# A change to a kernel

A Trainium2 kernel in raw Bass. Each change is traced through the code before it is run; then its result is given, and at the end why.

## The inputs

From the reference program:

~~~python
D_MODEL = 1024
BATCH = 1
SEQ = 128
DEPTH = 2
DEC_BATCH = 1
DEC_SEQ = 512
PAST_LEN = 128
F32 = jnp.float32
EPS = 1e-6
GRID_W = 64
N_EVEN = (DEPTH + 1) // 2
N_ODD = DEPTH // 2
MOD_CHUNKS = 6
H_A = 8
NOPE_DIM = 64
ROPE_DIM = 32
QK_DIM = NOPE_DIM + ROPE_DIM
V_DIM = 64
Q_RANK = 256
KV_RANK = 128
ROPE_BASE = 10000.0
ROPE_PAIRS_PER_AXIS = ROPE_DIM // 4
Q_BLOCK = 128
CONV_CH = D_MODEL // 2
CONV_W = 31
A_IN = Q_RANK + KV_RANK + ROPE_DIM + 2 * CONV_CH
A_OUT = H_A * V_DIM + CONV_CH
H_C = 8
DK = D_MODEL // H_C
DV = D_MODEL // H_C
SHORT_CONV = 3
CHUNK = 64
QKV_DIM = 2 * H_C * DK + H_C * DV
C_IN = QKV_DIM + H_C * DV + 4 * H_C
N_GROUPS = 4
EXPERTS_PER_GROUP = 4
N_EXPERTS = N_GROUPS * EXPERTS_PER_GROUP
TOP_K = 2
D_EXPERT = 256
kernel_name = 'hybrid_mla_conformer_deltanet_hmoe_diffusion_step'
~~~

The reference program's inputs, by name, type and shape:

~~~text
x_prompt: float32 [1, 128, 1024]
x_sample: float32 [1, 512, 1024]
cache_ckv: float32 [1, 1, 128, 128]
cache_krope: float32 [1, 1, 128, 32]
state_fwd: float32 [1, 1, 8, 128, 128]
state_bwd: float32 [1, 1, 8, 128, 128]
c: float32 [1, 1024]
c_ctx: float32 [1024]
w_mod: float32 [2, 1024, 6144]
b_mod: float32 [2, 6144]
g_norm1: float32 [2, 1024]
g_norm2: float32 [2, 1024]
a_w_in: float32 [1, 1024, 1440]
a_g_q_lat: float32 [1, 256]
a_w_uq: float32 [1, 256, 768]
a_g_qn: float32 [1, 96]
a_g_kv_lat: float32 [1, 128]
a_w_uk: float32 [1, 128, 512]
a_w_uv: float32 [1, 128, 512]
a_g_kn: float32 [1, 96]
a_conv_w: float32 [1, 31, 512]
a_conv_b: float32 [1, 512]
a_ln_g: float32 [1, 512]
a_ln_b: float32 [1, 512]
a_w_out: float32 [1, 1024, 1024]
c_w_in: float32 [1, 1024, 4128]
c_conv_w: float32 [1, 3, 3072]
c_a_log: float32 [1, 2, 8]
c_dt_bias: float32 [1, 2, 8]
c_g_onorm: float32 [1, 128]
c_w_out: float32 [1, 1024, 1024]
m_w_gr: float32 [2, 1024, 4]
m_b_gr: float32 [2, 4]
m_w_er: float32 [2, 1024, 16]
m_b_er: float32 [2, 16]
m_w_gate: float32 [2, 16, 1024, 256]
m_w_up: float32 [2, 16, 1024, 256]
m_w_down: float32 [2, 16, 256, 1024]
~~~

## The kernel

This version passes the check below. Parts that the changes do not touch are left out, as marked.

~~~python
# ... lines 1 to 4 stand in the diff
F32 = mybir.dt.float32
I32 = mybir.dt.int32
ALU = mybir.AluOpType
ACT = mybir.ActivationFunctionType
AX = mybir.AxisListType
P = 128
D = 1024
KC = D // P
NT = 5
T = NT * P
SEQ, DEC = 128, 512
EPS = 1e-6
H, NOPE, ROPE, VD = 8, 64, 32, 64
QK = NOPE + ROPE
QR, KVR = 256, 128
LAT = QR + KVR + ROPE
CW, CC = 31, 4
PADC = CW // 2
UPAD = PADC + SEQ + PADC + DEC + PADC
CONV = SEQ + PADC + DEC
KVT = NT + 1
DK = 128
QKV = 3 * H * DK
SC = 3
CPAD = 1 + SEQ + 1 + DEC + 1
CV = SEQ + 1 + DEC
# ... lines 31 to 33 left out
DE = 256
# ... lines 35 to 40 left out
def const_fields():
# ... lines 42 to 51 left out
    f["eye32"] = (r % 32 == j)
# ... lines 53 to 76 left out
CONST_W = [("ident", P), ("tri_f", P), ("tri_b", P), ("ones", P), ("before", P),
           ("mask", 5 * 32), ("eye32", 32), ("cos", 64), ("sin", 64), ("extra_no", XTRA * NE), ("expert", NE), ("row_id", 2 * NT), ("prefer", 4), ("pad_row", 2 * LT),
# ... lines 79 to 84 left out
def build_program(nc, I, O):
    with ExitStack() as ctx:
# ... lines 87 to 102 left out
        def S(name):
            name = again.get(name, (name, 0))[0]
            if name not in sems:
                sems[name] = ctx.enter_context(nc.semaphore(name))
            return sems[name]
        def count_wait(eng, name, n):
            eng.wait_ge(S(name), n + again.get(name, (name, 0))[1])
# ... lines 110 to 121 left out
        psum = ctx.enter_context(nc.psum_tensor("psum", [P, 8 * 512], F32))
# ... lines 123 to 134 left out
        def C(name, *dims):
            o, w = CONST_AT[name]
            return view(consts, o, *(dims or (w,)))
# ... lines 138 to 140 left out
        def bank(b, n=512, off=0):
            return psum[:, b * 512 + off:b * 512 + off + n]
        def rep(ap, n, axis):
            a = ap.unsqueeze(axis)
            shape = list(a.shape)
            shape[axis] = n
            return a.to_broadcast(shape)
# ... lines 148 to 151 left out
        ident = C("ident")
# ... lines 153 to 236 left out
        def block_rows(pe, w, out, k0, k1):
            for k in range(k0, k1):
                for j in range(4):
                    c0 = (k - k0) * 512 + j * P
                    m = pe.matmul(out[32 * j:32 * j + 2, :], cond[:, k, :], w[:, c0:c0 + P], start=(k == 0), stop=(k == KC - 1))
# ... lines 242 to 317 left out
        def norm0_act(act):
# ... lines 319 to 321 left out
            act.activation(rstd, ss, ACT.Sqrt, scale=1.0 / D, bias=C("eps")).then_inc(S("norm_rms"), 1)
# ... lines 323 to 419 left out
        def in0_pe(pe):
# ... lines 421 to 431 left out
            for fc in range(CC):
# ... lines 433 to 437 left out
                for o, n, dst in ((SEQ, DEC, (bank(b), bank(b + 1))), (0, SEQ, (bank(b + 2, P), bank(b + 2, P, P)))):
                    for s, out in ((2, dst[0]), (1, dst[1])):
                        for k in range(KC):
                            c0 = k * 512 + fc * P
                            m = pe.matmul(out, ring[:, s, c0:c0 + P], hT[:, k, o:o + n], start=(k == 0), stop=(k == KC - 1))
# ... lines 443 to 459 left out
            for t in range(NT):
# ... lines 461 to 463 left out
                for half in range(2):
                    for k in range(2):
                        c0 = k * H * QK + half * 384
                        m = pe.matmul(bank(b + half, 384), cqT[:, k, tok(t)], ring[:, 0, c0:c0 + 384],
# ... lines 468 to 497 left out
        def in0_act(act):
# ... lines 499 to 511 left out
            for j in range(2):
                act.wait_ge(S("in0_latT"), j + 1)
                act.mul(cqT[:, j, :], psum[:, j * 1024:j * 1024 + T], PRM("g_q_lat")[:, j:j + 1]).then_inc(S("in0_latT_ev"), 1)
# ... lines 515 to 551 left out
        def taps(dve, channels, n):
            for _ in range(n):
# ... lines 554 to 556 left out
                fc = next((f for f in open_ if f not in unflushed), None)
# ... lines 558 to 575 left out
        def in0_dve(dve):
# ... lines 577 to 622 left out
            for raw, rs, gain, n, t0 in ((qraw, ssq, "g_qn", NT, 1), (kraw, ssk, "g_kn", KVT, 2)):
# ... lines 624 to 630 left out
                cs, sn = rep(C("cos", 4, 16), H, 2), rep(C("sin", 4, 16), H, 2)
# ... lines 632 to 671 left out
        def attn0_pe(pe):
# ... lines 673 to 691 left out
            def values(u):
                qt, h = u // H, u % H
                k0, nk = keys_of(u)
                pe.wait_ge(S("at_pt"), u + 1)
                if h == 0 and qt >= 1:
                    pe.wait_ge(S("at_o"), qt)
                for j in range(nk):
                    m = pe.matmul(bank(6, VD, h * VD), PTs[u % 2][:, tok(j)], vall[:, k0 + j, h * VD:(h + 1) * VD],
                                  start=(j == 0), stop=(j == nk - 1))
                m.then_inc(S("at_pv"), 1)
# ... lines 702 to 711 left out
            for u in range(UNITS):
# ... lines 713 to 725 left out
                values(u)
# ... lines 727 to 830 left out
        def out_pe(pe, l, lhs):
            o = 2 * l + 1
            def project(n):
                nb, t = n // NT, n % NT
                if t == 0:
                    pe.wait_ge(S(f"out{l}_w{nb}"), 16)
                if n >= 4:
                    pe.wait_ge(S("out_ev"), l * (2 * NT) + n - 3)
                for k in range(KC):
                    m = pe.matmul(bank(n % 4), lhs[:, k, tok(t)], ring[:, OUT_SLOT[l][nb], k * 512:(k + 1) * 512],
                                  start=(k == 0), stop=(k == KC - 1))
                m.then_inc(S("out_mm"), 1)
# ... lines 843 to 858 left out
            for n in range(2 * NT):
                project(n)
# ... lines 861 to 970 left out
        def route_pe(pe, l):
            pe.wait_ge(S("rt_by_dve"), l * 5 + 2)
            pe.matmul(bank(5, (NT + 1) * NE), C("before"), MS.rearrange("p t e -> p (t e)"), start=True, stop=False)
            for d in range(1, NT + 1):
                n = NT + 1 - d
                m = pe.matmul(bank(5, n * NE, d * NE), C("ones"), MS[:, 0:n, :].rearrange("p t e -> p (t e)"), start=False, stop=(d == NT))
# ... lines 977 to 986 left out
        def route_dve(dve, l):
# ... lines 988 to 991 left out
            def first_max(val, onehot_of):
# ... lines 993 to 996 left out
                dve.tensor_tensor(tmp, tmp, rep(C("prefer"), NGR, 1), ALU.mult)
# ... lines 998 to 1040 left out
            dve.tensor_tensor(te(PX), bank(5, (NT + 1) * NE), C("is_count"), ALU.subtract)
            dve.drain()
            dve.tensor_tensor(ends, rep(te(PX), NT - 1, 2), rep(C("tile_ends"), (NT + 1) * NE, 1), ALU.is_ge)
# ... lines 1044 to 1046 left out
            dve.tensor_tensor_scan(cum, C("ones")[:, 0:NE], Q[:, NT, :], 0.0, ALU.mult, ALU.add)
            dve.tensor_scalar(over, Q[:, 0:NT, :], 1.0, None, ALU.min)
            dve.scalar_tensor_tensor(out=te(V[:, 1]), in0=te(Q[:, 0:NT, :]), scalar=-float(P), in1=te(PX[:, 0:NT, :]), op0=ALU.mult, op1=ALU.add)
            dve.tensor_tensor(V[:, 0], Q[:, 0:NT, :], rep(C("expert"), NT, 1), ALU.add)
# ... lines 1051 to 1053 left out
            dve.scalar_tensor_tensor(out=skip, in0=skip, scalar=float(NE - 1), in1=C("expert"), op0=ALU.add, op1=ALU.subtract)
# ... lines 1055 to 1064 left out
            dve.tensor_tensor(LBx[:, :, 2, :], rep(C("list_no"), 2 * NT, 1), rep(RT[:, 0, :], LT, 2), ALU.is_equal)
            dve.tensor_tensor(onehot[:, 0:NT, :], rep(C("iota"), NT, 1), rep(RT[:, 1, 0:NT], P, 2), ALU.is_equal)
            dve.drain()
            dve.tensor_tensor(LBx[:, :, 0, :], LBx[:, :, 2, :], rep(C("row_id"), LT, 2), ALU.mult)
            for k in range(2):
                m = dve.tensor_tensor(LBx[:, k * NT:(k + 1) * NT, 1, :], LBx[:, k * NT:(k + 1) * NT, 2, :], rep(C("row_id")[:, 0:NT], LT, 2), ALU.mult)
            m.then_inc(S("rt_by_dve"), 1)
            dve.tensor_tensor(onehot[:, NT:2 * NT, :], rep(C("iota"), NT, 1), rep(RT[:, 1, NT:2 * NT], P, 2), ALU.is_equal).then_inc(S("rt_by_dve"), 1)
            dve.tensor_tensor(le, C("extra_no", XTRA, NE), rep(cum, XTRA, 1), ALU.is_ge)
# ... lines 1074 to 1084 left out
            dve.tensor_tensor(idxf, rep(free, 2, 1), C("pad_row", 2, LT), ALU.mult)
# ... lines 1086 to 1089 left out
        GU = 2 * DE
# ... lines 1091 to 1196 left out
        def moe_pe(pe, l):
# ... lines 1198 to 1206 left out
            def gate_up(s, q):
                for half in range(2):
                    for f in range(2):
                        for k in range(KC):
                            c0 = k * GU + half * DE + f * P
                            m = pe.matmul(bank((2, 4)[half] + (1, 3)[half] * q, P, f * P), gu_slot[s][:, c0:c0 + P], xgT[:, q, k, :],
                                          start=(k == 0), stop=(k == KC - 1))
                    m.then_inc(S(f"moe{l}_{('gate', 'gu')[half]}_mm"), 1)
# ... lines 1215 to 1290 left out
        def comb_weigh(act, l, t):
            count_wait(act, f"cb_y{t}", 32 * (l + 1))
            act.mul(y1[:, t, :], y1[:, t, :], wk[:, 0, t:t + 1]).then_inc(S("cb_w1"), 1)
# ... lines 1294 to 1301 left out
        def comb0_act(act):
            def square(t):
# ... lines 1304 to 1306 left out
                act.activation(rstd[:, t:t + 1], ss[:, t:t + 1], ACT.Sqrt, scale=1.0 / D, bias=C("eps")).then_inc(S("norm_rms"), 1)
# ... lines 1308 to 1344 left out
        beta = view(small, G0 + 160, NT, 2, H)
# ... lines 1346 to 1354 left out
        dec = view(small, G0 + 720, NT, 2, H)
# ... lines 1356 to 1359 left out
        def heads_sp(sp):
# ... lines 1361 to 1383 left out
            for h in range(H):
                if h + 1 < H:
                    decay_rows(h + 1)
                if h >= 1:
                    count_wait(sp, "hd_sv", 10 * h)
# ... lines 1389 to 1406 left out
        def gates_pe(pe):
# ... lines 1408 to 1414 left out
            for t in range(NT):
                for d in range(2):
                    pe.matmul(bank(1, H, (t * 2 + d) * H), C("tri_b" if d else "tri_f"), gg[:, t, d, :], start=True, stop=True)
            m = pe.matmul(bank(2, NT * 2 * H), C("ones"), gg.rearrange("p t d h -> p (t d h)"), start=True, stop=True)
# ... lines 1419 to 1422 left out
        def gates_act(act):
# ... lines 1424 to 1427 left out
            act.activation(beta.rearrange("p t d h -> p t (d h)"), gts[:, :, 0:16], ACT.Exp, scale=-1.0).then_inc(S("g1_by_act"), 1)
# ... lines 1429 to 1435 left out
            act.activation(dec, dec, ACT.Exp).then_inc(S("g1_by_act"), 1)
# ... lines 1437 to 1439 left out
        def gates_dve(dve):
# ... lines 1441 to 1449 left out
            dve.tensor_scalar(beta, beta, 1.0, None, ALU.add)
            dve.drain()
            dve.reciprocal(beta, beta)
# ... lines 1453 to 1460 left out
            dve.tensor_tensor(dec, glast, gc, ALU.subtract).then_inc(S("g1_by_dve"), 1)
            for src, dst in ((beta, betam), (gc, gcm)):
# ... lines 1463 to 1467 left out
            dve.tensor_tensor(dec, dec, beta, ALU.mult)
# ... lines 1469 to 1473 left out
        vt = [at(B1 + 2560 + 640 * i, NT, DK) for i in range(2)]
        AT = [at(B1 + 3840 + 1280 * i, 10, P) for i in range(2)]
        NTm = at(B1 + 6400, 10, P)
        TTc = at(B1 + 7680, 10, 32)
        UUc = at(B1 + 8000, 10, 32)
        PPc = at(B1 + 8320, 10, 32)
        neg = at(B1 + 8640, 10, 32)
        UU = at(B1 + 8960, 10, P)
# ... lines 1482 to 1484 left out
        RR = view(ring[:, 2, :], 1792, 2, P)
        vn = view(ring[:, 2, :], 2048, 2, P)
        vs = view(ring[:, 2, :], 2304, 2, P)
        sqk = view(ring[:, 2, :], 2560, NT, P)
        cp = view(modN_flat, 0, 3, CPAD)
        kf = view(modN_flat, 3 * CPAD, CV)
        vf = view(modN_flat, 3 * CPAD + CV, CV)
        qf = [view(modN_flat, 3 * CPAD + 2 * CV, CV), view(hbuf_flat, 10 * P, CV)]
        gcrow = view(hbuf_flat, 0, 10 * P)
        qsq = view(junk, P, CV)
        ssk1 = view(small, 40, NT)
        rk = view(small, 45, NT)
        rq = [view(small, 50 + NT * i, NT) for i in range(2)]
        egr = [view(small, 60 + 2 * NT * i, NT, 2) for i in range(2)]
        eps_col = view(small, 80, 1)
        cols = lambda t: (0 if t == 0 else CV - DEC + (t - 1) * P)
        zs0 = [at(B1 + o, 512) for o in (6400, 6912, 7680, 8192, 3840)]
        zs1 = at(B1, NT, 512)
        MAT = {(t, d): 5 * d + (4 if t == 0 else t - 1) for t in range(NT) for d in range(2)}
        JOB = (1, 0, 2)
        STEPS = [[(0, 0), (0, 1)]] + [[(1 + i, 0), (NT - 1 - i, 1)] for i in range(NT - 1)]
        LAST = len(STEPS) - 1
        g3 = lambda ap, n: ap.rearrange("p (a b) -> p a b", a=n)
        QD = lambda q: slice(32 * q, 32 * q + 32)
        IN = [slice(0, 64), slice(64, 128)]
        OUT = [slice(64, 128), slice(0, 64)]
        pair = lambda g, b: (2 * b + 1 - g, 2 * b + g)
# ... lines 1512 to 1517 stand in the diff
                for c in range(c0, c1):
                    u, k = c // KC, c % KC
                    j, half, un = JOB[u // 2], u % 2, 6 * n + u
                    if c == 0:
                        count_wait(pe, f"hd_w{s}", 48 * (n // 2 + 1))
                    if k == 0 and un >= 2:
                        count_wait(pe, "hd_cp", un - 1)
                    o, w = ((0, 3 * P), (3 * P, 2 * P))[half]
                    c0k = (k * 3 + j) * P
                    m = pe.matmul(bank(un % 2, w), ring[:, s, c0k:c0k + P], hT[:, k, o:o + w], start=(k == 0), stop=(k == KC - 1))
                    if k == KC - 1:
                        m.then_inc(S("hd_pj"), 1)
            def project_z(c0, c1):
                for c in range(c0, min(c1, NT * KC)):
                    t, k = c // KC, c % KC
                    if c == 0:
                        pe.wait_ge(S("z1_w0"), 16)
                        count_wait(pe, "hd_cp", 6 * H)
                    if k == 0 and t >= 2:
                        pe.wait_ge(S("z1_ev"), t - 1)
                    m = pe.matmul(bank(t % 2), hT[:, k, tok(t)], ring[:, 0, k * 512:(k + 1) * 512], start=(k == 0), stop=(k == KC - 1))
                    if k == KC - 1:
                        m.then_inc(S("z1_mm"), 1)
            def tile_bank(t):
                return bank(3, P) if t == 0 else bank(2, P, (t - 1) * P)
            def k_to_tokens(n):
                count_wait(pe, "hd_silu", 3 * n + 1)
                if n >= 1:
                    count_wait(pe, "hd_v", n)
                for t in range(NT):
                    m = pe.transpose(tile_bank(t), kf[:, cols(t):cols(t) + P], ident)
                m.then_inc(S("hd_kT"), 1)
            def kn_to_features(n):
                count_wait(pe, "hd_kn", n + 1)
                for t in range(NT):
                    m = pe.transpose(tile_bank(t), kn[n % 2][:, t, :], ident)
                m.then_inc(S("hd_tkn"), 1)
            def key_products(n):
                count_wait(pe, "hd_knT", n + 1)
                for t in range(NT):
                    m = pe.matmul(tile_bank(t), knT[n % 2][:, t, :], knT[n % 2][:, t, :], start=True, stop=True)
                m.then_inc(S("hd_kk"), 1)
# ... lines 1560 to 1568 stand in the diff
            def v_to_tokens(n):
                count_wait(pe, "hd_silu", 3 * n + 3)
                count_wait(pe, "hd_at", n + 1)
                for t in range(NT):
                    m = pe.transpose(tile_bank(t), vf[:, cols(t):cols(t) + P], ident)
                m.then_inc(S("hd_vT"), 1)
            def blocks(g, b, lhs, rhs):
                for i in range(5):
# ... lines 1577 to 1583 stand in the diff
                for lev in range(1, 5):
# ... lines 1585 to 1595 stand in the diff
                        for b in range(2):
# ... lines 1597 to 1602 stand in the diff
                    for i in range(5):
                        m = pe.matmul(bank(6 + g, 32, 32 * i)[QD(o), :], UUc[QD(o), 5 * g + i, :], PPc[QD(o), 5 * g + i, :], start=True, stop=True)
                    m.then_inc(S("hd_tp"), 1)
                    for i in range(5):
                        for b in range(2):
                            o, n = pair(g, b)
# ... lines 1609 to 1620 stand in the diff
                    if g == 0:
                        count_wait(pe, "hd_p", 11 * h + 11)
                    else:
                        count_wait(pe, "hd_own", 5 * h + 4)
                    for i in range(5):
                        m = pe.matmul(bank(4 + g, 64, 64 * i)[IN[g], :], PP6[OUT[g], i, :], UU[OUT[g], 5 * g + i, OUT[g]], start=True, stop=True)
                    m.then_inc(S("hd_ut"), 1)
            def keys_on_state(h, si):
                for c, (t, d) in enumerate(STEPS[si]):
                    if si == 1:
                        count_wait(pe, f"hd_st{c}", 16 * (h + 1))
                    else:
                        count_wait(pe, "hd_state", 6 * h + 2 * (si - 2) + c + 1)
                    pe.matmul(bank(xb(c), P), knT[h % 2][:, t, :], St[:, c, :], start=True, stop=True).then_inc(S("hd_ks"), 1)
            def solve(h, si):
# ... lines 1636 to 1642 stand in the diff
                    count_wait(pe, "hd_o", 10 * h + 2 * (si - 1) + c + 1)
                    pe.matmul(bank(yb_(c), P, 2 * P), qf[h % 2][:, cols(t):cols(t) + P], St[:, c, :], start=True, stop=True)
            def values(h, si):
                for c, (t, d) in enumerate(STEPS[si]):
                    count_wait(pe, "hd_vn", 18 * h + 4 * si + ((2 if si < LAST else 1) * (c + 1)))
                    m = pe.matmul(bank(yb_(c), P), AT[h % 2][:, MAT[(t, d)], :], vn[:, c, :], start=True, stop=True)
# ... lines 1649 to 1708 stand in the diff
                j, half, un = JOB[u // 2], u % 2, 6 * n + u
                count_wait(act, "hd_pj", un + 1)
                if n == 0:
                    count_wait(act, "hd_zero", 2)
                else:
                    count_wait(act, "hd_conv", 3 * (n - 1) + u // 2 + 1)
                b = bank(un % 2)
                if half == 0:
                    act.copy(cp[:, j, 1:1 + SEQ], b[:, 0:P])
                    act.copy(cp[:, j, 2 + SEQ:2 + SEQ + 2 * P], b[:, P:3 * P]).then_inc(S("hd_cp"), 1)
                else:
                    act.copy(cp[:, j, 2 + SEQ + 2 * P:2 + SEQ + DEC], b[:, 0:2 * P]).then_inc(S("hd_cp"), 1)
            def take_z(t):
                act.wait_ge(S("z1_mm"), t + 1)
                act.activation(zs0[t], bank(t % 2), ACT.Silu).then_inc(S("z1_ev"), 1)
            def silu(n, order, buf):
                count_wait(act, "hd_conv", 3 * n + order + 1)
                act.activation(buf, buf, ACT.Silu).then_inc(S("hd_silu"), 1)
# ... lines 1727 to 1732 stand in the diff
                        if m0 <= m < m1:
                            act.activation(AT[n % 2][:, m, :], gcrow[:, m * P:(m + 1) * P], ACT.Abs, scale=-1.0, bias=gc[:, t, d, n:n + 1])
            def decays(n):
                act.drain()
                act.activation(AT[n % 2], AT[n % 2], ACT.Exp, scale=-1.0).then_inc(S("hd_d"), 1)
            def key_norms(n):
                count_wait(act, "hd_kT", n + 1)
                for t in range(NT):
                    src = bank(3, P) if t == 0 else bank(2, P, (t - 1) * P)
                    act.activation(sqk[:, t, :], src, ACT.Square, accum_out=ssk1[:, t:t + 1])
                act.drain()
                act.activation(rk, ssk1, ACT.Sqrt, bias=eps_col).then_inc(S("hd_rk"), 1)
            def key_features(n):
                count_wait(act, "hd_tkn", n + 1)
                act.copy(knT[n % 2][:, 1:NT, :], g3(bank(2), 4))
                act.copy(knT[n % 2][:, 0, :], bank(3, P)).then_inc(S("hd_knT"), 1)
            def query_squares(n):
                count_wait(act, "hd_silu", 3 * n + 2)
                act.activation(qsq, qf[n % 2], ACT.Square).then_inc(S("hd_sq"), 1)
# ... lines 1752 to 1754 left out
            def value_tokens(n):
                count_wait(act, "hd_vT", n + 1)
                act.copy(vt[n % 2][:, 1:NT, :], g3(bank(2), 4))
                act.copy(vt[n % 2][:, 0, :], bank(3, P)).then_inc(S("hd_v"), 1)
            def diagonal_blocks(h):
                count_wait(act, "hd_nt", h + 1)
                for q in range(4):
                    m = act.activation(neg[QD(q), :, :], NTm[QD(q), :, QD(q)], ACT.Copy, scale=-1.0)
                m.then_inc(S("hd_own"), 1)
            def inverse_blocks(h):
                count_wait(act, "hd_t", 10 * h + 10)
                for q in range(4):
                    m = act.copy(TTp[QD(q), :, QD(q % 2)], TTc[QD(q), of(q // 2), :])
                m.then_inc(S("hd_own"), 1)
                for q in range(4):
                    m = act.copy(UU[QD(q), :, QD(q)], UUc[QD(q), :, :])
                m.then_inc(S("hd_own"), 1)
                query_norms(h)
                count_wait(act, "hd_nt_t", 12 * h + 12)
                act.copy(PP6[OUT[1], :, :], g3(bank(7, 320)[OUT[1], :], 5)).then_inc(S("hd_own"), 1)
                value_tokens(h)
                count_wait(act, "hd_ut", 4 * h + 4)
                act.activation(UU[IN[1], of(1), OUT[1]], g3(bank(5, 320)[IN[1], :], 5), ACT.Copy, scale=-1.0).then_inc(S("hd_own"), 1)
# ... lines 1778 to 1828 stand in the diff
                    take_unit(n, 5)
                    silu(n, 1, qf[n % 2])
                    query_squares(n)
            take_z(NT - 1)
            barrier(act, "act", "heads1")
        def heads_dve(dve):
            def conv(n, order, j, buf, taps=range(SC)):
                ch = j * H + n
                w = [PRM("sconv_w")[:, ch * SC + k:ch * SC + k + 1] for k in range(SC)]
                for k in taps:
                    if k == 0:
                        count_wait(dve, "hd_cp", 6 * n + 2 * order + 2)
                        m = dve.tensor_scalar(buf, cp[:, j, 0:CV], w[0], None, ALU.mult)
                    else:
                        dve.drain()
                        m = dve.scalar_tensor_tensor(out=buf, in0=cp[:, j, k:k + CV], scalar=w[k], in1=buf, op0=ALU.mult, op1=ALU.add)
                    if k == SC - 1:
                        m.then_inc(S("hd_conv"), 1)
            def normal_keys(n):
                count_wait(dve, "hd_rk", n + 1)
                dve.reciprocal(rk, rk)
                dve.drain()
                dve.tensor_tensor(kn[n % 2][:, 1:NT, :], g3(bank(2), 4), rep(rk[:, 1:NT], DK, 2), ALU.mult)
                dve.tensor_scalar(kn[n % 2][:, 0, :], bank(3, P), rk[:, 0:1], None, ALU.mult).then_inc(S("hd_kn"), 1)
# ... lines 1853 to 1858 left out
            def transition(n):
                count_wait(dve, "hd_kk", n + 1)
                count_wait(dve, "hd_masked", 2 * n + 2)
                for part in range(3):
                    m = product(NTm, part)
                m.then_inc(S("hd_nt"), 1)
# ... lines 1865 to 1877 left out
            def residuals(h, si):
                for c, (t, d) in enumerate(STEPS[si]):
                    count_wait(dve, "hd_ks", 8 * h + 2 * (si - 1) + c + 1)
                    dve.scalar_tensor_tensor(out=RR[:, c, :], in0=bank(xb(c), P), scalar=neg_eg[:, t, d, h:h + 1], in1=vt[h % 2][:, t, :],
                                             op0=ALU.mult, op1=ALU.add).then_inc(S("hd_r"), 1)
            def states(h, si):
                for c, (t, d) in enumerate(STEPS[si]):
                    count_wait(dve, "hd_sv", 10 * h + 2 * si + c + 1)
                    dve.scalar_tensor_tensor(out=St[:, c, :], in0=St[:, c, :], scalar=elast[:, t, d, h:h + 1], in1=bank(yb_(c), P, P),
                                             op0=ALU.mult, op1=ALU.add).then_inc(S("hd_state"), 1)
            def prompt_states(h):
                for c in range(2):
                    count_wait(dve, "hd_sv", 10 * h + c + 1)
                    if h > 0:
                        count_wait(dve, "hd_states", 32 * h)
                    dve.tensor_copy(St[:, 2 + c, :], bank(yb_(c), P, P)).then_inc(S("hd_fin"), 1)
            def outputs(h, si):
                for c, (t, d) in enumerate(STEPS[si]):
                    count_wait(dve, "hd_sv", 10 * h + 2 * si + c + 1)
                    o = oacc[:, t, h, :]
                    dve.drain()
                    if si == 0 and c == 0:
                        dve.tensor_scalar(o, bank(yb_(c), P), rq[h % 2][:, t:t + 1], None, ALU.mult).then_inc(S("hd_o"), 1)
                        continue
                    if 0 < si < 3:
                        dve.tensor_scalar(o, bank(yb_(c), P, 2 * P), egr[h % 2][:, t, d:d + 1], None, ALU.mult)
                        dve.drain()
                    elif si >= 3:
                        dve.scalar_tensor_tensor(out=o, in0=bank(yb_(c), P, 2 * P), scalar=egr[h % 2][:, t, d:d + 1], in1=o, op0=ALU.mult, op1=ALU.add)
                        dve.drain()
                    dve.scalar_tensor_tensor(out=o, in0=bank(yb_(c), P), scalar=rq[h % 2][:, t:t + 1], in1=o,
# ... lines 1909 to 1929 stand in the diff
                        count_wait(dve, "hd_nt_t", 12 * h + 2 * (lev - 1) + g + 1)
                        dve.tensor_tensor(PPc[:, of(g), :], g3(bank(4 + g, 160), 5), rep(mask_of(lev), 5, 1), ALU.mult).then_inc(S("hd_p"), 1)
                    if lev < SC:
                        conv(h, 2, 2, vf, (lev,))
                    else:
                        attention(h, lev - SC)
# ... lines 1936 to 1943 stand in the diff
                    dve.tensor_copy(flat(PPc, g), bank(4 + g, 160)).then_inc(S("hd_p"), 1)
                attention(h, 2)
                for g in range(2):
                    o, n5 = pair(g, g)
                    count_wait(dve, "hd_tp", 10 * h + 8 + g + 1)
                    dve.tensor_scalar(TTp[QD(o), :, QD(n5 % 2)], g3(bank(6 + g, 160)[QD(o), :], 5), -1.0, None, ALU.mult).then_inc(S("hd_u"), 1)
                for g, b in ((0, 1), (1, 0), (0, 0), (1, 1)):
                    o, n5 = pair(g, b)
                    count_wait(dve, "hd_ut", 4 * h + g + 1)
                    dve.tensor_scalar(UU[QD(n5), of(g), QD(o)], g3(bank(4 + g, 160)[QD(n5), :], 5), -1.0, None, ALU.mult).then_inc(S("hd_u"), 1)
                count_wait(dve, "hd_nt_t", 12 * h + 11)
                dve.tensor_copy(PP6[OUT[0], :, :], g3(bank(6, 320)[OUT[0], :], 5)).then_inc(S("hd_p"), 1)
# ... lines 1956 to 1979 stand in the diff
        def heads_pool(pool):
            pool.memset(UU, 0.0)
            pool.memset(TTp, 0.0)
            pool.drain()
            pool.memset(cp[:, :, :], 0.0).then_inc(S("hd_zero"), 1)
            for h in range(H):
                A = AT[h % 2]
                count_wait(pool, "hd_d", h + 1)
                if h >= 1:
                    count_wait(pool, "hd_nt_t", 12 * h)
                pool.tensor_tensor(A[:, 0:5, :], A[:, 0:5, :], rep(C("tri_f"), 5, 1), ALU.mult)
                pool.tensor_tensor(A[:, 5:10, :], A[:, 5:10, :], rep(C("tri_b"), 5, 1), ALU.mult).then_inc(S("hd_masked"), 1)
                count_wait(pool, "hd_masked", 2 * h + 1)
                pool.tensor_tensor(NTm, A, rep(betam[:, h, :], P, 2), ALU.mult).then_inc(S("hd_masked"), 1)
            barrier(pool, "pool", "heads1")
        osq = at(B1 + 8704, NT * H // 2, DK)
        oT = hT
        oss = at(B1 + 11300, NT * H)
        def z1_pe(pe):
# ... lines 1999 to 2058 left out
        def _(sp):
# ... lines 2060 to 2071 left out
        def _(pe):
# ... lines 2073 to 2088 left out
        def _(act):
# ... lines 2090 to 2105 left out
        def _(dve):
# ... lines 2107 to 2121 left out
        def _(pool):
# ... lines 2123 to 2138 left out
def kernel(**inputs):
    import concourse.bacc as bacc
    from concourse.bass_utils import run_bass_kernel_spmd
# ... lines 2142 to 2158 left out
    arrays["params"] = np.ascontiguousarray(np.concatenate([fields[k] for k, _ in PARAM_W], 1))
    cf = const_fields()
    arrays["consts"] = np.ascontiguousarray(np.concatenate([cf[k] for k, _ in CONST_W], 1))
# ... lines 2162 to 2166 left out
    return tuple(r.results[0][f"out_{k}"] for k, _ in _OUTS)
~~~

## The check

Each version is built for the chip and then run in the instruction-level simulator with its race detector on. The run must end, and the outputs must be finite and agree with the reference within bounds. A version can fail by a data race, a semaphore race, a deadlock, NaN or inf, wrong values, a read of memory that it has not written, or a refusal by the build. The simulator fills memory that was never written with NaN and refuses most reads of bytes that still belong to an earlier tile.

## Change 1, to the kernel above

~~~diff
--- before.py
+++ after.py
@@ -1,4 +1,5 @@
 from contextlib import ExitStack
+from itertools import count
 import numpy as np
 import concourse.bass as bass
 from concourse import mybir
@@ -1512,6 +1513,7 @@
         of = lambda g: slice(5 * g, 5 * g + 5)
         xb = lambda c: 4 + 2 * c
         yb_ = lambda c: 5 + 2 * c
+        solved = lambda c, si: bank(xb(c), P, P) if si > 0 else bank(yb_(c), P, 2 * P)
         def heads_pe(pe):
             def project(n, c0, c1):
                 s = n % 2
@@ -1560,9 +1562,10 @@
             def query_products(n):
                 count_wait(pe, "hd_nt", n + 1)
                 count_wait(pe, "hd_silu", 3 * n + 2)
-                count_wait(pe, "hd_sq", n + 1)
                 for t in range(NT):
                     pe.matmul(tile_bank(t), knT[n % 2][:, t, :], qf[n % 2][:, cols(t):cols(t) + P], start=True, stop=True)
+            def query_sums(n):
+                count_wait(pe, "hd_sq", n + 1)
                 for t in range(NT):
                     m = pe.matmul(bank(3, 1, P + t), qsq[:, cols(t):cols(t) + P], C("ones")[:, 0:1], start=True, stop=True)
                 m.then_inc(S("hd_kq"), 1)
@@ -1577,7 +1580,7 @@
                     for q in range(4):
                         m = pe.matmul(bank(b, 32, 32 * i)[QD(q), :], lhs(5 * g + i, q), rhs(5 * g + i, q), start=True, stop=True)
                 return m
-            def levels(h):
+            def levels(h, fill):
                 if h >= 1:
                     count_wait(pe, "hd_o", 10 * h)
                     count_wait(pe, "hd_vn", 18 * h)
@@ -1585,11 +1588,18 @@
                     for g in range(2):
                         count_wait(pe, "hd_t", 10 * h + 2 * (lev - 1) + g + 1)
                         blocks(g, 4 + g, lambda m, q: NTm[QD(q), m, QD(q)], lambda m, q: TTc[QD(q), m, :]).then_inc(S("hd_nt_t"), 1)
-                    if lev == 1:
+                    if lev == 2:
                         query_products(h)
+                    else:
+                        fill(2 if lev == 1 else 1)
                     for g in range(2):
                         count_wait(pe, "hd_p", 11 * h + 2 * (lev - 1) + g + 1)
                         blocks(g, 6 + g, lambda m, q: UUc[QD(q), m, :], lambda m, q: PPc[QD(q), m, :]).then_inc(S("hd_tp"), 1)
+                    if lev == 2:
+                        query_sums(h)
+                        fill(1)
+                    else:
+                        fill(2)
                 for g in range(2):
                     count_wait(pe, "hd_t", 10 * h + 8 + g + 1)
                     for i in range(5):
@@ -1597,6 +1607,7 @@
                             o, n = pair(g, b)
                             m = pe.matmul(bank(4 + g, 32, 32 * i)[QD(o), :], NTm[QD(n), 5 * g + i, QD(o)], TTc[QD(n), 5 * g + i, :], start=True, stop=True)
                     m.then_inc(S("hd_nt_t"), 1)
+                fill(1)
                 for g in range(2):
                     count_wait(pe, "hd_p", 11 * h + 8 + g + 1)
                     o, n = pair(g, g)
@@ -1609,12 +1620,14 @@
                             m = pe.matmul(bank(4 + g, 32, 32 * i)[QD(n), :], PPc[QD(o), 5 * g + i, :], UUc[QD(o), 5 * g + i, :], start=True, stop=True)
                     m.then_inc(S("hd_ut"), 1)
                 v_to_tokens(h)
+                fill(1)
                 count_wait(pe, "hd_own", 5 * h + 2)
                 for g in range(2):
                     count_wait(pe, "hd_u", 7 * h + g + 1)
                     for i in range(5):
                         m = pe.matmul(bank(6 + g, 64, 64 * i)[OUT[g], :], NTm[IN[g], 5 * g + i, OUT[g]], TTp[IN[g], i, :], start=True, stop=True)
                     m.then_inc(S("hd_nt_t"), 1)
+                fill(2)
                 count_wait(pe, "hd_own", 5 * h + 3)
                 count_wait(pe, "hd_u", 7 * h + 6)
                 for g in range(2):
@@ -1636,7 +1649,7 @@
                 for c, (t, d) in enumerate(STEPS[si]):
                     if si > 0:
                         count_wait(pe, "hd_r", 8 * h + 2 * (si - 1) + c + 1)
-                    pe.matmul(bank(xb(c), P, P), UU[:, MAT[(t, d)], :], RR[:, c, :] if si > 0 else vt[h % 2][:, 0, :],
+                    pe.matmul(solved(c, si), UU[:, MAT[(t, d)], :], RR[:, c, :] if si > 0 else vt[h % 2][:, 0, :],
                               start=True, stop=True).then_inc(S("hd_tr"), 1)
             def queries_on_state(h, si):
                 for c, (t, d) in enumerate(STEPS[si]):
@@ -1649,60 +1662,67 @@
                     if si < LAST:
                         m = pe.matmul(bank(yb_(c), P, P), kn[h % 2][:, t, :], vs[:, c, :], start=True, stop=True)
                     m.then_inc(S("hd_sv"), 1)
-            project(0, 0, 48)
+            project(0, 0, 24)
             k_to_tokens(0)
+            project(0, 24, 32)
             kn_to_features(0)
+            project(0, 32, 40)
             key_products(0)
+            project(0, 40, 48)
             for h in range(H):
                 n = h + 1
                 more = n < H
-                def fill(c0, c1):
-                    if more:
-                        project(n, c0, c1)
-                    else:
-                        project_z(c0, c1)
-                levels(h)
+                chunks = count()
+                def fill(m):
+                    for _ in range(m):
+                        c = next(chunks)
+                        if more:
+                            project(n, c, c + 1)
+                        else:
+                            project_z(c, c + 1)
+                levels(h, fill)
+                fill(1)
                 count_wait(pe, "hd_u", 7 * (h + 1))
                 count_wait(pe, "hd_own", 5 * (h + 1))
                 count_wait(pe, "hd_v", h + 1)
                 solve(h, 0)
-                fill(0, 4)
+                keys_on_state(h, 1)
+                fill(3)
                 values(h, 0)
-                fill(4, 8)
-                keys_on_state(h, 1)
-                fill(8, 12)
                 solve(h, 1)
+                fill(3)
                 queries_on_state(h, 1)
-                fill(12, 16)
                 values(h, 1)
-                fill(16, 20)
-                keys_on_state(h, 2)
-                fill(20, 24)
-                solve(h, 2)
-                queries_on_state(h, 2)
-                fill(24, 27)
+                fill(1)
                 if more:
                     k_to_tokens(n)
+                fill(1)
+                keys_on_state(h, 2)
+                fill(2)
+                solve(h, 2)
+                fill(2)
+                queries_on_state(h, 2)
                 values(h, 2)
-                fill(27, 30)
-                keys_on_state(h, 3)
-                fill(30, 33)
-                solve(h, 3)
-                queries_on_state(h, 3)
-                fill(33, 36)
                 if more:
                     kn_to_features(n)
-                values(h, 3)
-                fill(36, 39)
-                keys_on_state(h, 4)
-                fill(39, 42)
+                fill(2)
+                keys_on_state(h, 3)
+                fill(2)
+                solve(h, 3)
+                fill(1)
                 if more:
                     key_products(n)
+                fill(1)
+                queries_on_state(h, 3)
+                values(h, 3)
+                fill(3)
+                keys_on_state(h, 4)
+                fill(3)
                 solve(h, 4)
+                fill(3)
                 queries_on_state(h, 4)
-                fill(42, 45)
                 values(h, 4)
-                fill(45, 48)
+                fill(5)
             barrier(pe, "pe", "heads1")
         def heads_act(act):
             def take_unit(n, u):
@@ -1727,6 +1747,8 @@
             def distances(n, m0, m1):
                 if m0 == 0:
                     count_wait(act, "hd_rows", 16 * (n + 2))
+                    if n >= 2:
+                        count_wait(act, "hd_sv", 10 * (n - 1))
                 for t in range(NT):
                     for d in range(2):
                         m = MAT[(t, d)]
@@ -1778,51 +1800,56 @@
             def new_values(h, si):
                 for c, (t, d) in enumerate(STEPS[si]):
                     count_wait(act, "hd_tr", 10 * h + 2 * si + c + 1)
-                    act.mul(vn[:, c, :], bank(xb(c), P, P), beta[:, t, d, h:h + 1]).then_inc(S("hd_vn"), 1)
+                    act.mul(vn[:, c, :], solved(c, si), beta[:, t, d, h:h + 1]).then_inc(S("hd_vn"), 1)
                     if si < LAST:
-                        act.mul(vs[:, c, :], bank(xb(c), P, P), dec[:, t, d, h:h + 1]).then_inc(S("hd_vn"), 1)
+                        act.mul(vs[:, c, :], solved(c, si), dec[:, t, d, h:h + 1]).then_inc(S("hd_vn"), 1)
             distances(0, 0, 10)
             decays(0)
-            for u in range(6):
-                take_unit(0, u)
-                if u == 2:
-                    silu(0, 0, kf)
-                if u == 5:
-                    silu(0, 1, qf[0])
+            take_unit(0, 0)
+            take_unit(0, 1)
+            silu(0, 0, kf)
+            take_unit(0, 2)
             key_norms(0)
+            take_unit(0, 3)
+            key_features(0)
+            take_unit(0, 4)
+            diagonal_blocks(0)
+            take_unit(0, 5)
+            silu(0, 1, qf[0])
             query_squares(0)
-            key_features(0)
             for h in range(H):
                 n = h + 1
                 more = n < H
-                diagonal_blocks(h)
+                if more:
+                    distances(n, 0, 10)
+                    decays(n)
                 silu(h, 2, vf)
+                if more:
+                    take_unit(n, 0)
                 inverse_blocks(h)
+                if more:
+                    take_unit(n, 1)
                 new_values(h, 0)
                 if more:
-                    take_unit(n, 0)
-                    distances(n, 0, 4)
-                new_values(h, 1)
-                if not more:
+                    silu(n, 0, kf)
+                else:
                     take_z(0)
                     take_z(1)
-                if more:
-                    take_unit(n, 1)
-                    distances(n, 4, 10)
-                    decays(n)
-                    silu(n, 0, kf)
-                    take_unit(n, 2)
-                new_values(h, 2)
-                if not more:
-                    take_z(2)
+                new_values(h, 1)
                 if more:
                     key_norms(n)
-                    take_unit(n, 3)
-                new_values(h, 3)
-                if not more:
-                    take_z(3)
+                    take_unit(n, 2)
+                else:
+                    take_z(2)
+                new_values(h, 2)
                 if more:
                     key_features(n)
+                    take_unit(n, 3)
+                else:
+                    take_z(3)
+                new_values(h, 3)
+                if more:
+                    diagonal_blocks(n)
                     take_unit(n, 4)
                 new_values(h, 4)
                 if more:
@@ -1909,21 +1936,23 @@
                                              op0=ALU.mult, op1=ALU.add).then_inc(S("hd_o"), 1)
             mask_of = lambda lev: C("mask")[:, 32 * lev:32 * lev + 32]
             flat = lambda v, g: v[:, of(g), :].rearrange("p a b -> p (a b)")
+            def unit_inverses(h):
+                count_wait(dve, "hd_own", 5 * h + 1)
+                dve.tensor_tensor(UUc, neg, rep(mask_of(0), 10, 1), ALU.mult)
+                dve.drain()
+                dve.tensor_tensor(UUc, UUc, rep(C("eye32"), 10, 1), ALU.add)
+                dve.drain()
+                for g in range(2):
+                    dve.transpose(flat(TTc, g), flat(UUc, g)).then_inc(S("hd_t"), 1)
             dve.memset(eps_col, EPS).then_inc(S("hd_zero"), 1)
             conv(0, 0, 1, kf)
-            conv(0, 1, 0, qf[0])
             normal_keys(0)
             transition(0)
+            conv(0, 1, 0, qf[0])
+            unit_inverses(0)
             for h in range(H):
                 n = h + 1
                 more = n < H
-                count_wait(dve, "hd_own", 5 * h + 1)
-                dve.tensor_tensor(UUc, neg, rep(mask_of(0), 10, 1), ALU.mult)
-                dve.drain()
-                dve.tensor_tensor(UUc, UUc, rep(C("eye32"), 10, 1), ALU.add)
-                dve.drain()
-                for g in range(2):
-                    dve.transpose(flat(TTc, g), flat(UUc, g)).then_inc(S("hd_t"), 1)
                 conv(h, 2, 2, vf, (0,))
                 for lev in range(1, 5):
                     for g in range(2):
@@ -1936,8 +1965,7 @@
                     for g in range(2):
                         count_wait(dve, "hd_tp", 10 * h + 2 * (lev - 1) + g + 1)
                         dve.tensor_tensor(TTc[:, of(g), :], TTc[:, of(g), :], g3(bank(6 + g, 160), 5), ALU.subtract)
-                    dve.drain()
-                    for g in range(2):
+                        dve.drain()
                         dve.transpose(flat(UUc, g), flat(TTc, g)).then_inc(S("hd_t"), 1)
                 for g in range(2):
                     count_wait(dve, "hd_nt_t", 12 * h + 8 + g + 1)
@@ -1956,24 +1984,26 @@
                 query_scales(h)
                 count_wait(dve, "hd_ut", 4 * h + 3)
                 dve.tensor_scalar(UU[IN[0], of(0), OUT[0]], g3(bank(4, 320)[IN[0], :], 5), -1.0, None, ALU.mult).then_inc(S("hd_u"), 1)
+                if more:
+                    conv(n, 0, 1, kf)
+                residuals(h, 1)
                 prompt_states(h)
                 outputs(h, 0)
-                residuals(h, 1)
                 states(h, 1)
-                if more:
-                    conv(n, 0, 1, kf)
                 residuals(h, 2)
                 outputs(h, 1)
+                if more:
+                    normal_keys(n)
                 states(h, 2)
                 residuals(h, 3)
                 outputs(h, 2)
                 if more:
-                    normal_keys(n)
+                    transition(n)
                 states(h, 3)
                 residuals(h, 4)
                 outputs(h, 3)
                 if more:
-                    transition(n)
+                    unit_inverses(n)
                     conv(n, 1, 0, qf[n % 2])
                 outputs(h, 4)
             barrier(dve, "dve", "heads1")
~~~

### Trace

1. Hunks in order.
 - Import `count`; `solved(c, si)`: step 0's solve moves to bank 5/7, columns 256..383.
 - `query_products` is split; `query_sums` carries the `hd_sq` wait and the `hd_kq` increment (bank 3).
 - `levels(h, fill)` interleaves single projection chunks (banks 0/1).
 - The PE prologue and head loop are reordered; `keys_on_state(h, 1)` precedes `values(h, 0)`.
 - ACT: `distances`/`decays` move to the head's start with a new `hd_sv` wait; `diagonal_blocks(n)`, `take_unit`, `silu` and `take_z` move.
 - DVE: `unit_inverses` is hoisted into the previous head; transposes go out per g; `residuals(h, 1)` goes first.

2. Chunk count per head. Level 1 takes 2+2, level 2 takes 1, levels 3 and 4 take 3 each: 11. The next fills give 12, 13, 15, and the one after `levels` 16. Then 19, 22, 23, 24, 26, 28, 30, 32, 33, 34, 37, 40, 43, 48. All six units of 8 are complete. For head 7, `min(c1, NT * KC)` makes chunks 40..47 empty.

3. Prologue, deadlock? PE unit 2 needs `hd_cp` 1 (`take_unit(0, 0)`). `k_to_tokens(0)` needs `hd_silu` 1, which needs `conv(0, 0, 1)` and `hd_cp` 2. Units 3, 4, 5 need `hd_cp` 2, 3, 4; ACT takes units 2 and 3 before anything that depends on units 4 and 5. `diagonal_blocks(0)` needs `transition(0)`, which DVE now runs before `conv(0, 1, 0)`; that needs `hd_cp` 4, from `take_unit(0, 3)`. `unit_inverses(0)` needs `hd_own` 1. Every wait has an earlier producer.

4. Middle head, h=3, n=4, front half. Unit 24's first chunk needs `hd_cp` 23 and unit 25's needs 24, both met by the end of head 2's ACT loop. Unit 24 finishes after level 3 (8 chunks). ACT's `take_unit(4, 0)` needs `hd_pj` 25 and precedes `inverse_blocks(3)`; levels 1 to 3 need DVE, the weight load behind `hd_w0` and work already finished on ACT, so PE gets there. `take_unit(4, 1)` needs 16 chunks, given by the `fill(1)` after `levels`, before PE's wait on `hd_own` 20. Unit 26 then needs `hd_cp` 25, already met by `take_unit(4, 0)`.

5. Back half. `conv(4, 0, 1, kf)` needs `hd_cp` 26, from `take_unit(4, 1)`, which ACT does before `new_values(3, 0)`. `k_to_tokens` needs that silu; `key_norms` follows `new_values(h, 1)`; `take_unit(n, 2)` needs 24 chunks, reached before `keys_on_state(h, 2)`. `normal_keys` feeds `kn_to_features`, issued after `values(h, 2)`, and ACT's `key_features` follows `new_values(h, 2)`. `take_unit(n, 3)` needs 32 chunks, reached before `solve(h, 3)`. DVE's `transition(n)` needs `key_products`, which follows `solve(h, 3)`; that solve needs `residuals(h, 3)`, earlier on DVE. `queries_on_state(h, 3)` needs `outputs(h, 2)`, also earlier. `diagonal_blocks(n)` needs only `hd_nt`; `take_unit(n, 4)` needs 40 chunks, after `keys_on_state(h, 4)`, whose `states(h, 3)` follows `transition`. No cycle.

6. Does step 0's solve collide in banks 5/7? Earlier readers are ACT (bank 5 by `hd_own` 5(h+1), bank 7 by 5h+4) and DVE (`hd_u` 7(h+1)); PE waits on all before `solve(h, 0)`. `values(h, 0)` writes the same bank after `hd_vn` 18h+2 and 18h+4, past both ACT reads of bank 5 and then 7. `queries_on_state(h, 1)` reuses columns 256.. after `hd_o`, which follows `prompt_states` in DVE's strict queue.

7. Banks 4/6 for the early `keys_on_state(h, 1)`: bank 4's last read is covered by `hd_u`, bank 6's by `hd_p` 11h+11 inside `levels`. `solve(h, 1)` re-enters each only after its `hd_r`. Could `vn` be overwritten under `values(h, 0)`? `new_values(h, 1)` waits for `hd_tr` of `solve(h, 1)`, a later matmul, and the Trainium skill's TensorE page says matmuls complete in program order.

8. `AT[n % 2]` is rewritten at the start of head h, last used by head h-1. The new `count_wait(act, "hd_sv", 10 * (n - 1))` is 10h, the end of head h-1's values. For n=1 the buffer has had no earlier head. The pool pass over `NTm` still waits `hd_nt_t` 12n.

9. Split query work. `query_products` needs `hd_nt` h+1 and `hd_silu` 3h+2, both from the previous head. `hd_kq` rises after level 2's inverse product, and `attention` starts on DVE in level 3 (`lev < SC` gives 1 and 2 to conv), so whatever waits for `hd_kq` there can be served. The body of `attention` is left out.

10. Per-g transposes: `UUc` half g is overwritten after that g's `hd_tp`; the `drain` inside the loop separates the subtract from the transpose. `hd_t` still rises 2 per level: 10h+1 and 10h+2 from `unit_inverses`, up to 10h+10. Hoisted `unit_inverses(n)` overwrites `UUc`/`TTc` after `hd_own` 5n+1, behind ACT's copies in `inverse_blocks(h)`, and after PE's products (`hd_ut` 4h+3 awaited by DVE).

11. Head 7's z tiles. `zs0[0]` and `zs0[1]` cover 6400..7424, inside `NTm`; ACT passed `hd_nt_t` 12h+12 first. `zs0[2]` and `zs0[3]` cover 7680..8704 (`TTc`, `UUc`, `PPc`, part of `neg`), free after `hd_ut` 4h+4. Chunks 16, 24, 32 need `z1_ev` 1, 2, 3, from `take_z(0)`, `take_z(1)`, `take_z(2)`; each stands ahead of an ACT wait that PE can still serve.

12. SP's lines after its `hd_sv` wait are left out: the `hd_st` load must not sit behind `hd_fin` of the same head, and the `z1_w0` load must not sit behind late head 7 events. The `hd_sv` 10h wait suggests the load comes directly after it, but no printed line settles this.

13. Weighing: no fault follows from the printed lines. The riskiest new access is ACT's early rewrite of `AT[n % 2]`, closed by the added `hd_sv` wait; next is step 0's solve in banks 5/7, closed by the `hd_vn` waits in `values`. The remaining doubt is SP's unseen order. A pass is forecast.

Verdict before the run: it passes the check (chance of passing: 82 in 100).

### Result

The version passed the check. It also gave the right result on a Trainium2 chip.

## Why change 1 passed

A near version failed with a data race:

~~~text
PsumBankConflict: PSUM bank conflict (core 0): Activation READ(psum) and the earlier PE WRITE(psum) both use PSUM bank 4, partitions 0-31, and nothing orders them: the earlier instruction is PE instruction #3136 and engine Activation is only synchronized with PE instructions through #3134.
Prior Instruction I-4302 :  PE Matmult wait:S[hd_st0]>=16 out=[dt.float32@psum_set+2048:[[4096, 128], [1, 128]]] in=[dt.float32@ring_set+9472:[[12288, 128], [1, 128]], dt.float32@arena_set+6528:[[16632, 128], [1, 128]]] start_tensor_calc=True stop_tensor_calc=True tile_size=(128, 128) tile_position=(0, 0)  update:S[hd_ks]++1
[cut]
~~~

From that version to this one:

~~~diff
--- before.py
+++ after.py
@@ -1514,4 +1514,5 @@
         xb = lambda c: 4 + 2 * c
         yb_ = lambda c: 5 + 2 * c
+        solved = lambda c, si: bank(xb(c), P, P) if si > 0 else bank(yb_(c), P, 2 * P)
         def heads_pe(pe):
             def project(n, c0, c1):
@@ -1649,5 +1650,5 @@
                     if si > 0:
                         count_wait(pe, "hd_r", 8 * h + 2 * (si - 1) + c + 1)
-                    pe.matmul(bank(xb(c), P, P), UU[:, MAT[(t, d)], :], RR[:, c, :] if si > 0 else vt[h % 2][:, 0, :],
+                    pe.matmul(solved(c, si), UU[:, MAT[(t, d)], :], RR[:, c, :] if si > 0 else vt[h % 2][:, 0, :],
                               start=True, stop=True).then_inc(S("hd_tr"), 1)
             def queries_on_state(h, si):
@@ -1800,7 +1801,7 @@
                 for c, (t, d) in enumerate(STEPS[si]):
                     count_wait(act, "hd_tr", 10 * h + 2 * si + c + 1)
-                    act.mul(vn[:, c, :], bank(xb(c), P, P), beta[:, t, d, h:h + 1]).then_inc(S("hd_vn"), 1)
+                    act.mul(vn[:, c, :], solved(c, si), beta[:, t, d, h:h + 1]).then_inc(S("hd_vn"), 1)
                     if si < LAST:
-                        act.mul(vs[:, c, :], bank(xb(c), P, P), dec[:, t, d, h:h + 1]).then_inc(S("hd_vn"), 1)
+                        act.mul(vs[:, c, :], solved(c, si), dec[:, t, d, h:h + 1]).then_inc(S("hd_vn"), 1)
             distances(0, 0, 10)
             decays(0)
~~~

The tightest place is the new order on PE: `solve(h, 0)`, `keys_on_state(h, 1)`, then `values(h, 0)`. Before the change `values(h, 0)` stood between the other two, and its `hd_vn` wait ordered ACT's reads before the keys matmul. Now that matmul, writing `bank(xb(c), P)` in banks 4 and 6, waits for `hd_st` and no ACT read.

The line that keeps it right is `solved = lambda c, si: bank(xb(c), P, P) if si > 0 else bank(yb_(c), P, 2 * P)`. It puts the step 0 result in banks 5 and 7. PE next enters those in `values(h, 0)`, after `hd_vn` 18h+2 for c=0 and 18h+4 for c=1, so both ACT reads of each bank are done.

The near version kept step 0 in `bank(xb(c), P, P)`. Its message names an Activation read and a PE write in bank 4. The write waits on `hd_st0` and increments `hd_ks`: it is `keys_on_state(h, 1)`, c=0. The read is likely `new_values(h, 0)`; ACT being synchronized through #3134, two before #3136, fits the c=0 solve. The columns differ, 0..127 against 128..255. The deciding rule is in the message and in the Trainium skill's PSUM page: one bank and quadrant collides at any address.

The trace in hindsight. The forecast was right. Step 6 decided it: it places step 0 in banks 5 and 7 and closes both ACT reads with `hd_vn` 18h+2 and 18h+4 before `values(h, 0)`. Step 7 clears banks 4 and 6 for the early keys matmul, but does not say that step 0's old home there would have collided, which is what the near run shows. The last step ranked the `AT[n % 2]` rewrite above this. Step 12 rested on left-out SP lines, and step 9 left the body of `attention` open; the pass settles both for the simulated run, where no deadlock or race appeared. Step 11 did not treat `zs0[4]`.

To carry over. When a matmul is moved ahead of one whose wait used to order another engine's PSUM reads, list those reads by bank, not by column, and find the wait or the change of bank that now separates them.
